# A change to a kernel

A Trainium2 kernel in raw Bass. Each change is traced through the code before it is run; then its result is given, and at the end why.

## The inputs

From the reference program:

~~~python
D_MODEL = 1024
BATCH = 1
SEQ = 256
DEPTH = 1
N_MEM = 256
EPS = 1e-6
NEG = -1e30
A_HEADS = 16
A_HEAD_DIM = 64
A_WIDTH = A_HEADS * A_HEAD_DIM
MOBA_BLOCK = 256
MOBA_TOPK = 3
MOBA_Q_CHUNK = 32
ROPE_THETA = 10000.0
B_HEADS = 8
B_KEY_DIM = 128
B_VAL_DIM = D_MODEL // B_HEADS
B_KEY_WIDTH = B_HEADS * B_KEY_DIM
B_VAL_WIDTH = B_HEADS * B_VAL_DIM
HGRN_CHUNK = 64
X_HEADS = 4
X_HEAD_DIM = D_MODEL // X_HEADS
FFN_HIDDEN = ((8 * D_MODEL + 3 * 256 - 1) // (3 * 256)) * 256
IN_WIDTHS = (A_WIDTH, A_WIDTH, A_WIDTH, B_KEY_WIDTH, B_KEY_WIDTH, B_VAL_WIDTH, B_VAL_WIDTH, D_MODEL, D_MODEL)
IN_WIDTH = A_WIDTH * 3 + B_KEY_WIDTH * 2 + B_VAL_WIDTH * 2 + D_MODEL * 2
DEPTH_2 = 2
N_MIXERS = 4
HEAD_DIM = 64
Q_BLOCK = 128
D_FF = 2816
NEG_2 = -1e30
FORCE = 1e9
NSA_HQ = 16
NSA_HKV = 4
CMP_BLOCK = 32
CMP_STRIDE = 16
CMP_HIDDEN = 256
SEL_BLOCK = 64
SEL_TOPK = 16
NSA_WINDOW = 512
NSA_IN = NSA_HQ * HEAD_DIM + 6 * NSA_HKV * HEAD_DIM + 3 * NSA_HQ
DIFF_H = 8
GDN_H = 8
def setup_inputs(seed=0):
    out = dict(first_inputs(seed))
    for name, value in second_inputs(seed + 1).items():
        if name != "x":
            out[name + "_2"] = value
    return out
def setup_inputs(seed=0):
    import zlib
    import numpy as np
    out = dict(_drawn_inputs(seed))
    spreads = {}
    factors = {'norm_mix_g': 3.833,
     'hgrn_norm_g': 5.602,
     'norm_x_g': 8.0,
     'norm_mem_g': 8.0,
     'norm_ffn_g': 2.885,
     'ffn1_norm_2': 4.095,
     'mix_norm_2': 2.791,
     'ffn2_norm_2': 5.061,
     'nsa_q_norm_2': 8.0,
     'nsa_k_norm_2': 8.0,
     'nsa_cmp_pos_2': 7.91,
     'diff_q_norm_2': 5.183,
     'diff_k_norm_2': 6.27,
     'diff_subln_2': 6.478}
    for name, (base, spread) in spreads.items():
        noise = np.random.default_rng([zlib.crc32(name.encode()), seed]).standard_normal(out[name].shape)
        drawn = base * np.exp(spread * noise) if base else spread * noise
        out[name] = __import__('jax').numpy.asarray(drawn.astype(out[name].dtype))
    for name, factor in factors.items():
        out[name] = (out[name] * factor).astype(out[name].dtype)
    return out
~~~

## The kernel

This version passes the check below. Parts that the changes do not touch are left out, as marked.

~~~python
import math
from contextlib import ExitStack
import numpy as np
import concourse.bass as bass
from concourse import mybir
D = 1024
S = 256
FF = 2816
EPS = 1e-6
NEG = -1e30
LAM_INIT = 0.8 - 0.6 * math.exp(-0.3 * 1)
PCOLS = {}
def _pcols():
    at = 0
# ... lines 15 to 24 left out
CCOLS = {}
def _ccols():
    at = 0
# ... lines 28 to 38 left out
def constants():
    c = np.zeros((128, NCON), np.float32)
    def put(name, a):
        at, n = CCOLS[name]
# ... lines 43 to 48 left out
    dist = np.concatenate([p[:, None] - p[None, :], 128 + p[:, None] - np.arange(256)[None, :]], 1)
# ... lines 50 to 56 left out
def compressed_constants():
# ... lines 58 to 60 left out
    bias = np.where(dc >= 0, -sl * dc, NEG)
# ... lines 62 to 68 left out
class Signal:
    def __init__(self, sem, step=1):
        self.sem, self.step, self.n, self.at = sem, step, 0, {}
    def tick(self, key):
        self.n += self.step
        self.at[key] = self.n
        return self.sem
class Queue:
    def __init__(self, e, counting):
        self.e, self.counting, self.seen = e, counting, {}
    def wait_ge(self, signal, key):
        value = signal.at.get(key, 0) if self.counting else signal.at[key]
        if self.seen.get(signal.sem, 0) < value:
            self.seen[signal.sem] = value
            self.e.wait_ge(signal.sem, value)
# ... lines 84 to 87 left out
LAGS = {"moba": 2, "nsa": 5, "diff": 4}
MAPS = {"moba": 16, "nsa": 32, "diff": 16}
WIN = {"b": 16, "qb": 12, "qa": 0, "ka": 4, "va": 8, "ib": 20, "og": 24, "ga": 28, "gb": 32}
ORDER = [(g, n) for n in range(4) for g in ("b", "qb")] + [(g, n) for g in ("qa", "ka", "va", "ib", "og", "ga", "gb") for n in range(4)]
LEVEL_PE = {16: 7, 18: 0, 19: 1, 21: 2, 22: 3, 24: 4, 25: 5, 27: 6}
LEVEL_PUT = {s + 1: lv for s, lv in LEVEL_PE.items()}
# ... lines 94 to 101 stand in the diff
        for i in ids:
            units.append(((name, i), A[src or name][i], 2048, False))
    def ffn(w_in, w_out):
        for c in range(11):
            add(w_in, (c, 11 + c))
        for i in range(16):
# ... lines 108 to 133 left out
def program(nc, A, out):
# ... lines 135 to 140 left out
    X = mybir.AxisListType.X
    add, sub, mult, amax = ALU.add, ALU.subtract, ALU.mult, ALU.max
# ... lines 143 to 155 left out
    with ctx:
# ... lines 157 to 168 left out
        HT = sb("HT", [128, 8, S])
# ... lines 170 to 172 left out
        SB = sb("SB", [128, 4, 384])
        PT = sb("PT", [128, 3, 384])
        TMP = sb("TMP", [128, 3, 512])
        STAT = sb("STAT", [128, 768])
        NA, NB = 4, 5
# ... lines 178 to 182 left out
        with nc.sbuf_tensor("XS", [128, 2, 2048], f32r) as XS:
# ... lines 184 to 187 left out
        FB = sb("FB", [128, NB * 2048 + 1024 + 2048])
        EA = FB[:, NB * 2048:NB * 2048 + 3072]
# ... lines 190 to 193 left out
        banks = [ctx.enter_context(nc.psum_tensor(f"bank{i}", [128, 512], f32)) for i in range(8)]
# ... lines 195 to 202 left out
        scored = signal("scored")
        posed = signal("posed")
        weighed = signal("weighed")
# ... lines 206 to 223 left out
        p_norm = signal("p_norm")
        sqd = signal("sqd")
        decay = signal("decay")
        expd = signal("expd")
        pt_done = signal("pt")
# ... lines 229 to 243 left out
        roped = signal("roped")
# ... lines 245 to 250 left out
        scaled = signal("scaled")
        maxed = signal("maxed")
        recip = signal("recip")
        diag_p = signal("diag_p")
        pair = signal("pair")
# ... lines 256 to 268 left out
        def stat(name, n):
            if name not in stat_of:
                stat_of[name] = stat_at[0]
                stat_at[0] += n
                assert stat_at[0] <= 768, "STAT"
            return STAT[:, stat_of[name]:stat_of[name] + n]
        def F(i):
            if i == 0:
                return F0
            return FA[:, (i - 1) * 2048:i * 2048] if i <= NA else FB[:, (i - 1 - NA) * 2048:(i - NA) * 2048]
        def tiles(ap, t):
            return ap.rearrange("p (k t) -> p k t", t=t)
# ... lines 281 to 285 left out
        def par(name, i=None):
            at, n = PCOLS[name]
            return PAR[:, at:at + n] if i is None else PAR[:, at + i:at + i + 1]
        def con(name):
            at, n = CCOLS[name]
            return CON[:, at:at + n]
# ... lines 292 to 299 left out
        def head(buf, h):
            b = h % 2 * 64
            return tiles(buf, 256)[b:b + 64, h // 2, :]
        ident, ones64, ones128 = con("ident"), con("ones64"), con("ones128")
        eps = con("eps")
        QA, KA, VA, GA, BT, KB, IB, OG, QB = [F(i) for i in range(1, 10)]
        OA, GB = QA, HT[:, :, :].rearrange("p k t -> p (k t)")
        OB, MB, MEM = QB, OG, IB
        KX, VX, QX = F(9), F(7), F(3)
        PX, PXT = tiles(F(4), 512), tiles(F(8), 512)
        ROOTS = [F0[:, 1024:1536], F0[:, 1536:2048]]
        R1, ACC, SQA, RR = F0[:, 0:264], F0[:, 264:776], F0[:, 776:1288], F0[:, 1288:1544]
        ACC2, SQB = F(1)[:, 0:512], F(1)[:, 512:1024]
# ... lines 313 to 316 left out
        SQX, SQM = F(3), F(9)
# ... lines 318 to 320 left out
        QN, VN, CMP, BLK = F(1), F(3), F(9), F(5)[:, 0:960]
        kd = [tiles(F(2)[:, n * 1024:n * 1024 + 1024], 256) for n in range(2)]
        vn = [tiles(VN[:, n * 512:n * 512 + 512], 256) for n in range(2)]
        CC, W2 = F0[:, 264:1224], F0[:, 1224:1480].rearrange("p (b k d) -> p b k d", b=2, k=2)
        SC, PCT = F0[:, 1480:1960], tiles(E0, 256)
        KC, K2 = F(6)[:, 1280:1408], F(6)[:, 1408:1536]
        HID = F(6)[:, 320:576].rearrange("p (k h n) -> p k h n", k=2, n=32)
        X1, X2 = F(6)[:, 1024:1144], F(6)[:, 1152:1272]
        PC, BDV = F(7)[:, 0:1024], F(7)[:, 1024:2048].rearrange("p (h r c) -> p h r c", h=4, r=2)
        CIN, KR1 = F(8)[:, 0:1024], F(8)[:, 1024:1536]
# ... lines 331 to 343 stand in the diff
            return i // 8, i % 8 // 4, i // 8 * 4 + i % 4
        def slope(name, i):
            return {"moba": lambda: 1.0, "nsa": lambda: NSLOPE[nsa_map(i)[2]], "diff": lambda: DSLOPE[i // 2]}[name]()
        def heavy(name, i):
            return name != "diff" or i % 2 == 1
        gates = stat("gates", 96)
        gv = gates.rearrange("p (j h c) -> p j h c", j=2, c=3)
        lam4 = stat("lam", 4)
        ncol = stat("ncol", 2)
        BANK = {}
        def in_bank(key):
            return banks[BANK[key]][:, :]
        def pt_slot(name, i):
            return {"moba": i, "nsa": 16 + i, "diff": 48 + i // 2}[name] % 3
        def pt_former(name, i):
            at = {"moba": i, "nsa": 16 + i, "diff": 48 + i // 2}[name] - 3
            if at < 0:
                return None
            return ("moba", at) if at < 16 else ("nsa", at - 16) if at < 48 else ("diff", 2 * (at - 48) + 1)
        BEFORE = {"x": "w_out", "ffn": "wo_x", "ffn1_0": "ffn", "mix_0": "ffn1_0", "ffn2_0": "nsa", "ffn1_1": "ffn2_0",
                  "mix_1": "ffn1_1", "ffn2_1": "diff"}
        fgg = stat("fgg", 8)
        def gain(stage, k):
            return fgg[:, k:k + 1] if stage == "ffn1_0" else par(GAIN.get(stage, stage), k)
# ... lines 368 to 372 left out
        def tensor(e, counting):
# ... lines 374 to 378 left out
            def take(kind, key):
                i = kinds[kind][turn[kind] % len(kinds[kind])]
                turn[kind] += 1
                for s, k in emptied.pop(i, ()):
                    q.wait_ge(s, k)
                BANK[key] = i
                return banks[i]
            def empties(key, *events):
                emptied[BANK[key]] = events
            def mm(o, l, r, start=True, stop=True):
                return e.matmul(o, l, r, start=start, stop=stop)
# ... lines 390 to 415 left out
            def unit_N(name, c, n, x, x_name, pieces, events, kind="main"):
                bs = [banks[BANK[name, c, "rows", j]] if n else take(kind, (name, c, "rows", j)) for j in range(2)]
# ... lines 418 to 451 left out
            def norm_sum(stage):
                b = take("aux", ("norm", stage))
                q.wait_ge(small["con"], 0)
# ... lines 455 to 462 left out
                empties(("norm", stage), (rinv, stage))
            def ffn(stage, w_in, w_out):
# ... lines 465 to 471 left out
                for m in range(8):
                    b = take("main", (w_out, "sum", m))
# ... lines 474 to 479 left out
                        t.then_inc(used.tick(u), 1)
                    empties((w_out, "sum", m), (hrow, (stage, m)))
            def scores(name, i, qh, kh, ready):
                b = take("aux", (name, "s", i))
                for s, k in ready:
                    q.wait_ge(s, k)
# ... lines 486 to 491 stand in the diff
                for c in range(3):
# ... lines 493 to 506 stand in the diff
                p = PT[:, pt_slot(name, i), :]
                q.wait_ge(pt_done, (name, i))
                mm(o, v(0), p[:, 0:256], start, False)
                mm(o[:, 128:256], v(1), p[:, 256:384], False, stop).then_inc(weighed.tick((name, i)), 1)
            def sum_squares(key, ones, *events, squares=SQ):
                b = take("aux", key)
                q.wait_ge(squared, key)
                mm(b[:, :], ones, squares).then_inc(summed.tick(key), 1)
                empties(key, *events)
            xT = two(XR)
            def first_unit():
                name = ("w_in", 16)
                b = take("main", name)
                w = tiles(WH[:, 0, :], 256), tiles(WL[:, 0, :], 256)
                q.wait_ge(lo_done, "first half")
# ... lines 522 to 528 left out
                empties(name, (rscaled, ("b", 0)))
            def first_units(g, n):
                if (g, n) == ("b", 0):
                    first_unit()
                elif g in ("qa", "ka"):
                    unit_T(("w_in", WIN[g] + n), xT, "mix", 8, (swapped, (g, n, 3)), (cosd, (g, n)))
                elif g in ("va", "ib"):
# ... lines 536 to 556 stand in the diff
                    for n in range(4):
                        at = (4 * g + n) * 128
                        t = mm(b[:, n * 128:n * 128 + 128], lhs[:, at:at + 128], rhs[:, at:at + 128])
                    t.then_inc(leveled.tick((lv, g)), 1)
                    empties(("level", lv, g), (copied, ("level", lv, g)) if lv in BLOCKS else (put, (lv, g)))
            def hgrn(s):
                if s == 16:
# ... lines 564 to 572 left out
                if s == 28:
# ... lines 574 to 576 left out
                    for g in range(2):
                        b = take("aux", ("rest", g))
# ... lines 579 to 597 left out
                if s in (32, 33):
                    for g in (2 * s - 64, 2 * s - 63):
                        b = take("aux", ("ob2", g))
                        q.wait_ge(squared, ("ob2", g))
                        mm(b[:, :], ones128, TMP[:, g % 2 * 2, :]).then_inc(summed.tick(("ob2", g)), 1)
# ... lines 603 to 638 left out
            def cross_turn(h):
                b = take("aux", ("xt", h))
                q.wait_ge(p_norm, ("x", h, 1))
# ... lines 642 to 647 left out
            def cross_out(h):
                b = take("aux", ("xo", h))
                q.wait_ge(pt_done, ("x", h))
# ... lines 651 to 722 left out
            def compressed_scores(G):
                q.wait_ge(normed, ("q", G))
                q.wait_ge(cmp_v, "kc")
                for odd in range(2):
                    b = take("aux" if odd else "one", ("sc", G, odd))
                    for j in range(2):
                        for n in range(2):
                            at = j * 30 + n * 15
# ... lines 731 to 765 left out
            for i in range(39):
# ... lines 767 to 773 left out
                if 0 <= i - 7 < 32:
                    G, n, h = nsa_map(i - 7)
                    rows, at = h % 2 * 64, h % 4 // 2 * 256
# ... lines 777 to 856 left out
                    weigh("diff", i - 7, b[:, h % 2 * 256:h % 2 * 256 + 256], lambda s: tiles(VD, D)[:, s, h * 128:h * 128 + 128])
# ... lines 858 to 882 left out
        def scalar(e, counting):
            q = Queue(e, counting)
            split = [0]
            def ahead(n):
                while split[0] < min(n, len(UNITS)):
# ... lines 888 to 895 left out
                    e.activation(split_at(u, cols)[0], RAW[:, u % NRAW, 0:cols], ACT.Copy).then_inc(hi_done.tick(u), 1)
            def asked(name, less=0):
                ahead(U[name] + NW - less)
            def norm_hi(stage, k, src):
                q.wait_ge(small["par"], 0)
                e.activation(two(XN[stage])[0][:, k, :], src, ACT.Copy, scale=gain(stage, k)).then_inc(xhi.tick((stage, k)), 1)
            def chunk_hi(stage, k):
# ... lines 903 to 911 left out
                if stage == "ffn1_0":
                    for m in (k - 1, k):
                        e.activation((SQB if n else ACC2)[:, m % 2 * 256:m % 2 * 256 + 256], HT[:, m, :], ACT.Square, scale=par("final_g", m)).then_inc(
                            sqd.tick((stage, "g", m)), 1)
                e.activation(SQA if n else ACC, HT[:, k - 1:k + 1, :].rearrange("p k t -> p (k t)"), ACT.Square).then_inc(sqd.tick((stage, n)), 1)
            def rsqrt_mean(stage):
                n = 260 if stage in WITH_COLS else 256
                b, r = in_bank(("norm", stage)), RN[stage][:, 0:n]
                q.wait_ge(small["con"], 0)
                q.wait_ge(ssq, stage)
                if stage == "ffn1_0":
                    e.activation(RR, b[:, 0:256], ACT.Ln, bias=eps, scale=0.125).then_inc(ln_done.tick("final"), 1)
                    q.wait_ge(ln_done, "final")
                    e.activation(r, RR, ACT.Exp, scale=-1.0).then_inc(rstd.tick("final2"), 1)
                    q.wait_ge(cols, "final")
                    e.activation(r, r, ACT.Ln, bias=eps, scale=0.125).then_inc(ln_done.tick("final2"), 1)
                    q.wait_ge(cols, "final2")
                    e.activation(r, r, ACT.Exp, scale=-0.5).then_inc(rinv.tick(stage), 1)
                    e.activation(RR, RR, ACT.Exp, scale=-0.5).then_inc(rstd.tick("final"), 1)
                    return
                e.activation(r, b[:, 0:n], ACT.Ln, bias=eps, scale=0.125).then_inc(ln_done.tick(stage), 1)
                q.wait_ge(ln_done, stage)
                e.activation(r, r, ACT.Exp, scale=-0.5).then_inc(rinv.tick(stage), 1)
            def high_part(key, src, buf, at, n):
                e.activation(buf[:, 0, at:at + n], src, ACT.Copy).then_inc(xhi.tick(key), 1)
            def sigmoid(key, dst, src=None):
                src = dst if src is None else src
                e.activation(dst, src, ACT.Exp, scale=-1.0).then_inc(sig1.tick(key), 1)
                q.wait_ge(sig1, key)
                e.activation(dst, dst, ACT.Ln, bias=con("one")[:, 0:1]).then_inc(sig2.tick(key), 1)
                q.wait_ge(sig2, key)
                e.activation(dst, dst, ACT.Exp, scale=-1.0).then_inc(gated.tick(key), 1)
            def copy(key, dst, src):
                e.activation(dst, src, ACT.Copy).then_inc(copied.tick(key), 1)
            def rows_copy(name, c, key, dst, stage):
                asked((name, 2 * c))
                asked((name, 2 * c + 1))
                for j in range(2):
                    q.wait_ge(*((used, U[(name, 2 * c + 1)]) if j else (rows0, (name, c))))
                    q.wait_ge(rinv, stage)
                    e.activation(dst(j), in_bank((name, c, "rows", j)), ACT.Copy, scale=r_col(stage, j)).then_inc(copied.tick((*key, j)), 1)
# ... lines 953 to 956 left out
            def rows_root(key, dst, former):
# ... lines 958 to 960 left out
                e.activation(dst, in_bank(key), ACT.Ln, bias=eps).then_inc(ln_done.tick(key), 1)
                q.wait_ge(ln_done, key)
                e.activation(dst, dst, ACT.Exp, scale=-0.5).then_inc(rstd.tick(key), 1)
# ... lines 964 to 968 left out
            def ffn(stage, w_in, w_out, after):
# ... lines 970 to 972 left out
                for c in range(11):
                    asked((w_in, c))
                    asked((w_in, 11 + c))
                    o = half(F(3), c % 4)
# ... lines 977 to 979 left out
                    high_part((stage, "act", c), half(F(4), c % 4), XF, c * 512, 512)
# ... lines 981 to 983 left out
                    asked((w_out, 2 * m + 1))
                    if after:
                        chunk_hi(after, m)
            def scores(name, i):
                s, st = slot(name, i), stat((name, i), 4)
                for n, (a, z) in enumerate(((0, 128), (128, 384))):
# ... lines 990 to 995 stand in the diff
                    q.wait_ge(weighed, pt_former(name, i))
                e.activation(PT[:, pt_slot(name, i), :], in_bank((name, "t", i))[:, 0:384], ACT.Copy).then_inc(
                    pt_done.tick((name, i)), 1)
            e.dma_start(PAR[:, :], A["par"]).then_inc(small["par"].tick(0), 16)
            e.preload_act_table_set("natural_log_exp_and_others")
            for k in range(8):
# ... lines 1002 to 1004 left out
            e.activation(WH[:, 0, 0:1024], RAW[:, 0, 0:1024], ACT.Copy).then_inc(hi_done.tick("first half"), 1)
            q.wait_ge(raw[0], 0)
            e.activation(WH[:, 0, 1024:2048], RAW[:, 0, 1024:2048], ACT.Copy).then_inc(hi_done.tick(0), 1)
# ... lines 1008 to 1010 left out
            l0, l1 = stat("l0", 8), stat("l1", 8)
            for n, x in enumerate((l0, l1)):
                q.wait_ge(lb_done, n)
                e.activation(x, x, ACT.Exp).then_inc(lb_exp.tick(n), 1)
            def first(g, n):
                if g in ("b", "ga", "gb", "og", "qb"):
                    q.wait_ge(rscaled, (g, n))
                    o = half({"b": BT, "og": OG, "ga": GA, "gb": GB, "qb": QB}[g], n)
                    if g in ("og", "qb"):
                        if n >= 2:
                            q.wait_ge({"qb": qb_done, "og": og_done}[g], n - 2)
                        elif g == "og":
                            q.wait_ge(roped, ("ka", 3))
# ... lines 1024 to 1026 left out
                if g in ("qa", "ka"):
                    i = {"qa": 0, "ka": 4}[g] + n
                    q.wait_ge(used, U[("w_in", i)])
                    if n >= 2:
                        q.wait_ge(roped, (g, n - 2))
                    elif g == "qa":
                        q.wait_ge(qb_done, 2 + n)
                    else:
                        q.wait_ge(roped, ("qa", 2 + n))
                    for c in range(4):
                        src = in_bank(("w_in", i))[(c ^ 1) * 32:(c ^ 1) * 32 + 32, :]
                        e.activation(TMP[c * 32:c * 32 + 32, n % 2, :], src, ACT.Copy).then_inc(swapped.tick((g, n, c)), 1)
            def second(g, n):
                if g == "b":
                    o = half(BT, n)
                    q.wait_ge(fg_done, (n, 1))
                    e.activation(half(KB, n), o, ACT.Identity, scale=-1.0, bias=con("one")[:, 0:1]).then_inc(kb_done.tick(n), 1)
# ... lines 1044 to 1053 left out
            def prepare(lv):
# ... lines 1055 to 1057 left out
                e.activation(QK, QK, ACT.Exp).then_inc(decay.tick(lv), 1)
            def first_units(s, g, n):
                if s == 8:
                    for m, (dst, src) in enumerate(((SIN, F(2)[:, 512:768]), (COS, F(2)[:, 0:256]))):
                        q.wait_ge(table_v, m)
                        if m == 0:
                            e.activation(dst, src, ACT.Sin, scale=con("sign")).then_inc(table.tick("sin"), 1)
                        else:
                            e.activation(dst, src, ACT.Sin, scale=-1.0, bias=con("halfpi")).then_inc(table.tick("cos"), 1)
                    e.preload_act_table_set("natural_log_exp_and_others")
                asked(("w_in", WIN[g] + n))
                if s in LEVEL_PUT and LEVEL_PUT[s] in BLOCKS:
                    products(LEVEL_PUT[s])
                if s - 1 in LEVEL_DECAY:
                    prepare(LEVEL_DECAY[s - 1])
                follow(None if g in ("va", "ib") else (g, n))
                if s == 0:
                    rsqrt_mean("mix")
# ... lines 1076 to 1092 stand in the diff
                    q.wait_ge(leveled, (lv, g))
                    b4 = in_bank(("level", lv, g)).rearrange("p (h b c) -> p h b c", h=2, b=2)
                    for a, n in BLOCKS[lv]:
                        rows, at = slice(a, a + n), slice(a + n, a + 2 * n)
                        copy(("level", lv, g), SHb[rows, 2 * g:2 * g + 2, 0:3:2, at], b4[rows, :, :, at])
            def hgrn(s):
                if s == 26:
# ... lines 1100 to 1102 left out
                    e.activation(o3[:, :, 1, :], b3[:, :, 1, :], ACT.Exp).then_inc(decay.tick(("rest", 1)), 1)
                    q.wait_ge(level_v, ("rest", "e"))
                    e.activation(o3[:, :, 0, :], o3[:, :, 0, :], ACT.Exp).then_inc(decay.tick(("rest", 0)), 1)
                if s in (32, 33):
                    for g in (2 * s - 64, 2 * s - 63):
# ... lines 1108 to 1111 left out
                        e.activation(r, in_bank(("ob2", g)), ACT.Ln, bias=eps).then_inc(ln_done.tick(("ob2", g)), 1)
                        q.wait_ge(ln_done, ("ob2", g))
                        e.activation(r, r, ACT.Exp, scale=-0.5).then_inc(rstd.tick(("ob2", g)), 1)
                if s in (31, 32):
                    for g in (2 * s - 62, 2 * s - 61):
# ... lines 1117 to 1120 left out
                        e.activation(TMP[:, g % 2 * 2, :], half(OB, g), ACT.Square).then_inc(squared.tick(("ob2", g)), 1)
# ... lines 1122 to 1126 left out
            for s, (g, n) in enumerate(ORDER):
# ... lines 1128 to 1133 left out
                for i in MOBA_STEPS.get(s, ()):
                    moba(i)
# ... lines 1136 to 1139 left out
            for j in range(8):
                asked(("w_br_hgrn", j) if j < 4 else ("wkv_x", j - 4))
                if j < 4:
                    if j == 0:
                        q.wait_ge(small["mem"], 0)
                        q.wait_ge(used, U[("w_in", 35)])
                    for k in (2 * j, 2 * j + 1):
                        norm_hi("mem", k, tiles(MEM, 256)[:, k, :])
                    if j == 0:
                        q.wait_ge(parts, ("ob", 7))
# ... lines 1150 to 1156 stand in the diff
                for n in {5: (0, 1), 6: (2,), 7: (3,)}.get(j, ()):
                    q.wait_ge(pair, ("moba", 2 * n + 1))
                    high_part(("oa", n), half(OA, n), XS, n * 512, 512)
            for n in range(4):
                asked(("w_br_attn", n))
                for k in (2 * n, 2 * n + 1):
# ... lines 1163 to 1170 left out
            def cross_exp(h):
                st, b = stat(("x", h), 4), in_bank(("xs", h))
                q.wait_ge(xmax, (h, 1))
                for j in range(2):
                    e.activation(PX[:, h, j * 256:j * 256 + 256], b[:, j * 256:j * 256 + 256], ACT.Exp, bias=st[:, j:j + 1],
                                 scale=1.0 / 16, accum_out=st[:, 2 + j:3 + j]).then_inc(expd.tick(("x", h, j)), 1)
            def cross_scale(h):
                st = stat(("x", h), 4)
                q.wait_ge(recip, ("x", h))
                for j in range(2):
                    p = PX[:, h, j * 256:j * 256 + 256]
                    e.activation(p, p, ACT.Copy, scale=st[:, 2 + j:3 + j]).then_inc(p_norm.tick(("x", h, j)), 1)
# ... lines 1183 to 1194 left out
            for h in range(4):
# ... lines 1196 to 1198 left out
                e.activation(PXT[:, h, :], in_bank(("xt", h))[:, :], ACT.Copy).then_inc(pt_done.tick(("x", h)), 1)
# ... lines 1200 to 1226 left out
            def nsa_values(n):
                q.wait_ge(used, U[("nsa_w_in", 7 + 2 * n)])
                for j in range(2):
                    e.activation(vn[n][:, j, :], in_bank(("nsa_w_in", 7 + 2 * n))[:, j * 256:j * 256 + 256], ACT.Copy,
                                 scale=r_col("mix_0", j)).then_inc(copied.tick(("vn", n, j)), 1)
            def gelu(n):
                q.wait_ge(cmp_v, ("g4", n))
                e.activation(X2, X2, ACT.Exp).then_inc(cmp_act.tick(("gelu", n)), 1)
            def out_hi(G):
                q.wait_ge(cmp_pe, ("out", G))
                q.wait_ge(weighed, ("nsa", 8 * G + 7))
# ... lines 1238 to 1243 left out
            for j in range(2):
                e.activation(gates[:, j * 48:j * 48 + 48], in_bank(("nsa_gate", 0))[:, j * 48:j * 48 + 48], ACT.Exp,
                             scale=ncol[:, j:j + 1]).then_inc(sig1.tick(("gate", j)), 1)
            q.wait_ge(sig1, ("gate", 1))
            e.activation(gates, gates, ACT.Ln, bias=con("one")[:, 0:1]).then_inc(sig2.tick("gate"), 1)
            q.wait_ge(sig2, "gate")
            e.activation(gates, gates, ACT.Exp, scale=-1.0).then_inc(gated.tick("gate"), 1)
# ... lines 1251 to 1371 left out
        def vector(e, counting):
            q = Queue(e, counting)
            split = [0]
            def ahead(n):
                while split[0] < min(n, len(UNITS)):
# ... lines 1377 to 1383 left out
                    e.tensor_tensor(lo, RAW[:, u % NRAW, 0:cols], hi.bitcast(f32), sub).then_inc(lo_done.tick(u), 1)
            def asked(name, less=0):
                ahead(U[name] + NW - less)
            def norm_lo(stage, k, src):
                hi, lo = two(XN[stage])
                q.wait_ge(xhi, (stage, k))
                e.scalar_tensor_tensor(lo[:, k, :], src, gain(stage, k), hi[:, k, :].bitcast(f32), mult, sub).then_inc(parts.tick((stage, k)), 1)
# ... lines 1391 to 1409 left out
            def scale(key, u, dst, stage):
# ... lines 1411 to 1413 left out
            def low_part(key, src, buf, at, n):
                q.wait_ge(xhi, key)
                e.tensor_tensor(buf[:, 1, at:at + n], src, buf[:, 0, at:at + n].bitcast(f32), sub).then_inc(parts.tick(key), 1)
# ... lines 1417 to 1422 left out
            def add_block(stage, k, src, factor, before):
# ... lines 1424 to 1428 left out
                else:
                    e.scalar_tensor_tensor(h, src, factor, h, mult, add).then_inc(hrow.tick((stage, k)), 1)
# ... lines 1431 to 1448 left out
            def ffn(stage, w_in, w_out, before, after, factor):
# ... lines 1450 to 1471 left out
                for m in range(8):
# ... lines 1473 to 1475 left out
                    add_block(stage, m, in_bank((w_out, "sum", m))[:, 0:256], factor, before)
                    if after:
                        chunk_lo(after, m)
            def scores(name, i):
                s, b, st = slot(name, i), in_bank((name, "s", i)), stat((name, i), 4)
                q.wait_ge(scored, (name, i))
                if former(name, i) >= 0:
                    j = former(name, i)
                    q.wait_ge(posed, (name, j if heavy(name, j) else j + 1))
                if name == "moba":
                    e.scalar_tensor_tensor(s, b[:, 0:384], 0.125, con("causal"), mult, add).then_inc(scaled.tick((name, i)), 1)
                else:
                    e.scalar_tensor_tensor(s, b[:, 0:384], 0.125 / slope(name, i), con("dist"), mult, sub).then_inc(scaled.tick((name, i)), 1)
                q.wait_ge(scaled, (name, i))
                for n, (a, z) in enumerate(((0, 128), (128, 384))):
                    e.tensor_reduce(st[:, n:n + 1], s[:, a:z], X, amax, negate=True).then_inc(maxed.tick((name, i, n)), 1)
# ... lines 1492 to 1497 stand in the diff
                e.reciprocal(r, r).then_inc(recip.tick((name, i)), 1)
                q.wait_ge(recip, (name, i))
                if factor is not None:
                    e.tensor_tensor(r, r, factor, mult).then_inc(recip.tick((name, i, "f")), 1)
                    q.wait_ge(recip, (name, i, "f"))
                if name == "moba":
                    return
                if i >= 8:
                    j = i - 8
                    q.wait_ge(posed, (name, j if heavy(name, j) else j + 1))
                dg = tiles(DIAGS[name][i % 8], 128)
                for j in range(2):
                    e.tensor_scalar(dg[:, j, :], ident, r[:, j:j + 1], None, mult).then_inc(diag_p.tick((name, i, j)), 1)
# ... lines 1511 to 1513 left out
            q.wait_ge(hi_done, "first half")
            e.tensor_tensor(WL[:, 0, 0:1024], RAW[:, 0, 0:1024], WH[:, 0, 0:1024].bitcast(f32), sub).then_inc(lo_done.tick("first half"), 1)
            q.wait_ge(hi_done, 0)
            e.tensor_tensor(WL[:, 0, 1024:2048], RAW[:, 0, 1024:2048], WH[:, 0, 1024:2048].bitcast(f32), sub).then_inc(lo_done.tick(0), 1)
# ... lines 1518 to 1524 left out
            e.tensor_tensor(lb, par("lb0"), par("lb1"), amax).then_inc(lb_done.tick("max"), 1)
            q.wait_ge(lb_done, "max")
            e.tensor_tensor(l0, par("lb0"), lb, sub).then_inc(lb_done.tick(0), 1)
            e.tensor_tensor(l1, par("lb1"), lb, sub).then_inc(lb_done.tick(1), 1)
# ... lines 1529 to 1531 left out
            e.reciprocal(l1, l1).then_inc(lb_done.tick("recip"), 1)
            q.wait_ge(lb_done, "recip")
# ... lines 1534 to 1536 left out
            def tables(part):
# ... lines 1538 to 1541 left out
                if part == 0:
# ... lines 1543 to 1545 left out
                    e.tensor_copy(ang, QA[:, 0:256].bitcast(i32)).then_inc(table_v.tick("a"), 1)
                    q.wait_ge(table_v, "a")
                    e.tensor_scalar(ang, ang, con("invf"), None, mult).then_inc(table_v.tick("b"), 1)
# ... lines 1549 to 1551 left out
                    e.tensor_scalar(kk, kk, 12582912.0, None, sub).then_inc(table_v.tick("d"), 1)
# ... lines 1553 to 1560 left out
                e.tensor_scalar(rr, rr, 3.141592, -3.141592, ALU.min, amax).then_inc(table_v.tick(0), 1)
                q.wait_ge(table_v, 0)
                e.scalar_tensor_tensor(ang, rr, -1.0, rr, mult, amax).then_inc(table_v.tick(1), 1)
# ... lines 1564 to 1569 left out
            def first(g, n):
# ... lines 1571 to 1583 left out
            def second(g, n):
# ... lines 1585 to 1591 left out
                if g == "qb":
                    o = half(QB, n)
                    q.wait_ge(gated, ("qb", n))
                    e.scalar_tensor_tensor(o, o, 128.0 ** -0.5, TMP[:, n % 2, :], mult, mult).then_inc(qb_done.tick(n), 1)
                if g in ("qa", "ka"):
# ... lines 1597 to 1600 left out
                    e.tensor_tensor(o, o, TMP[:, n % 2, :], add).then_inc(roped.tick((g, n)), 1)
                if g == "og":
                    o = half(OG, n)
                    q.wait_ge(gated, ("og", n))
                    e.tensor_tensor(o, o, TMP[:, n % 2, :], mult).then_inc(og_done.tick(n), 1)
            behind, further = [], []
            def follow(now=None):
                if behind:
                    first(*behind[0])
# ... lines 1610 to 1613 left out
            def scans(n):
                q.wait_ge(logf, n)
                q.wait_ge(small["con"], 0)
                for m in range(4):
                    oo = half(BT, n)[:, m * 128:m * 128 + 128]
                    e.tensor_tensor_scan(oo, con("one"), oo, 0.0, mult, add).then_inc(scan.tick((n, m)), 1)
            def first_units(s, g, n):
                if s in (5, 7):
                    tables(s // 7)
                follow(None if g in ("va", "ib") else (g, n))
# ... lines 1624 to 1639 stand in the diff
                q.wait_ge(msk_done, 0)
                if lv != 7:
                    q.wait_ge(copied, ("level", 1, 3))
                for g in range(4):
                    q.wait_ge(leveled, (lv, g))
                    e.copy_predicated(SHb[:, 2 * g:2 * g + 2, 0:3:2, :], mask,
# ... lines 1646 to 1649 left out
            def level_decay(lv):
# ... lines 1651 to 1662 left out
                e.tensor_tensor(o4[:, :, 1, :], b4[:, :, 1, :], bm, sub).then_inc(level_v.tick((lv, "d")), 1)
                e.tensor_tensor(o4[:, :, 0, :], bm, b4[:, :, 0, :], sub).then_inc(level_v.tick((lv, "e")), 1)
# ... lines 1665 to 1671 left out
            def hgrn(s):
# ... lines 1673 to 1677 left out
                if s == 26:
                    end = b3[:, :, 0, 127:128].to_broadcast([128, 8, 128])
                    q.wait_ge(leveled, (5, 3))
                    e.tensor_tensor(o3[:, :, 0, :], end, b3[:, :, 0, :], sub).then_inc(level_v.tick(("rest", "e")), 1)
# ... lines 1682 to 1700 left out
            for s, (g, n) in enumerate(ORDER):
# ... lines 1702 to 1709 left out
                for i in MOBA_STEPS.get(s, ()):
                    moba(i)
# ... lines 1712 to 1718 left out
            for j in range(8):
# ... lines 1720 to 1722 left out
                        norm_lo("mem", k, tiles(MEM, 256)[:, k, :])
                    if j == 1:
                        q.wait_ge(sqd, "mem")
                        q.wait_ge(hgrn_o, 3)
                        add_up(SQM, "mem")
                if 1 <= j <= 4:
# ... lines 1729 to 1735 stand in the diff
                    low_part(("oa", n), half(OA, n), XS, n * 512, 512)
            scale(("kx", 3), U[("wkv_x", 3)], half(KX, 3), "mem")
            for n in range(4):
                asked(("w_br_attn", n))
                for m in range(2):
                    k = 2 * n + m
# ... lines 1742 to 1751 left out
            for n in range(4):
                asked(("wq_x", n))
                if n:
                    scale(("qx", n - 1), U[("wq_x", n - 1)], half(QX, n - 1), "x")
            def cross_max(h):
                st, b = stat(("x", h), 4), in_bank(("xs", h))
                q.wait_ge(cross, ("s", h))
                e.tensor_reduce(st[:, 0:2], tiles(b[:, :], 256), X, amax, negate=True).then_inc(xmax.tick((h, 0)), 1)
                q.wait_ge(xmax, (h, 0))
                e.tensor_scalar(st[:, 0:2], st[:, 0:2], 1.0 / 16, None, mult).then_inc(xmax.tick((h, 1)), 1)
            def cross_recip(h):
                st = stat(("x", h), 4)
                q.wait_ge(expd, ("x", h, 1))
                e.reciprocal(st[:, 2:4], st[:, 2:4]).then_inc(recip.tick(("x", h)), 1)
# ... lines 1766 to 1800 left out
            def blocks(n, a2):
                c5 = CMP[:, n * 1024:n * 1024 + 1024].rearrange("p (h s r) -> p h s r", h=4, r=16)
                blk = BLK.rearrange("p (i h n) -> p i h n", h=4, n=15)
                at = PCOLS["pos_k" if n == 0 else "pos_v"][0]
# ... lines 1805 to 1824 left out
            def gelu(n):
# ... lines 1826 to 1828 left out
                e.reciprocal(X2, X2).then_inc(cmp_v.tick(("g6", n)), 1)
# ... lines 1830 to 1838 left out
            def compressed_max(G):
                at = G * 120
# ... lines 1841 to 1852 left out
                e.tensor_tensor(s8, s8, bc(m, 15, 2), sub).then_inc(cmp_v.tick(("sub", G)), 1)
            def compressed_weights(G):
                at = G * 120
# ... lines 1856 to 1928 left out
                e.tensor_tensor(lam4[:, 2:3], lam4[:, 1:2], lam4[:, 0:1], sub).then_inc(lam_v.tick("diff"), 1)
# ... lines 1930 to 2052 left out
def layout(i):
# ... lines 2054 to 2066 left out
    def posed(p):
# ... lines 2068 to 2108 left out
~~~

## The check

Each version is built for the chip and then run in the instruction-level simulator with its race detector on. The run must end, and the outputs must be finite and agree with the reference within bounds. A version can fail by a data race, a semaphore race, a deadlock, NaN or inf, wrong values, a read of memory that it has not written, or a refusal by the build. The simulator fills memory that was never written with NaN and refuses most reads of bytes that still belong to an earlier tile.

## Change 1, to the kernel above

~~~diff
--- before.py
+++ after.py
@@ -94,8 +94,7 @@
 LEVEL_DECAY = {16: 0, 17: 1, 19: 2, 20: 3, 22: 4, 23: 5, 25: 6}
 LEVEL_QK = {17: 0, 18: 1, 20: 2, 21: 3, 23: 4, 24: 5, 26: 6}
 BLOCKS = {0: ((0, 64),), 1: ((0, 32), (64, 32))}
-MOBA_STEPS = {29: (0, 1), 30: (2,), 31: (3, 4), 32: (5,), 33: (6, 7), 34: (8,), 35: (9, 10), 36: (11,), 37: (12, 13),
-              **{s: (s - 24,) for s in range(38, 44)}}
+MOBA_STEPS = {29: (0,), 30: (1,), 32: (2,), 33: (3,), 35: (4,), 36: (5,), 38: (6,), 39: (7,), 41: (8,), 42: (9,), 43: (10,)}
 def weight_units(A):
     units = []
     def add(name, ids, src=None):
@@ -331,13 +330,22 @@
         HR = F(8)[:, 1024:2048].rearrange("p (k h g n) -> p k h g n", k=2, h=4, n=32)
         QD, KD, VD, OD = F(1), F(2), F(3), F(4)
         LAM, RS_O = F(5)[:, 256:512], F(5)[:, 512:1024]
-        SLOTS = {"moba": [SB[:, n, :] for n in range(4)],
+        SLOTS = {"moba": [SB[:, n, :] for n in range(4)] + [F(5)[:, n * 384:n * 384 + 384] for n in range(4)],
                  "nsa": [SB[:, n, :] for n in range(4)] + [F(5)[:, 960 + n * 384:1344 + n * 384] for n in range(2)],
                  "diff": [SB[:, n, :] for n in range(4)] + [F(6)[:, n * 384:n * 384 + 384] for n in range(4)]}
-        DIAGS = {"nsa": [F(4)[:, n * 256:n * 256 + 256] for n in range(8)],
+        LATER = {"moba": F(5), "nsa": F(5)[:, 960:1728], "diff": F(6)}
+        DIAGS = {"moba": [F(6)[:, n * 256:n * 256 + 256] for n in range(8)],
+                 "nsa": [F(4)[:, n * 256:n * 256 + 256] for n in range(8)],
                  "diff": [F(7)[:, n * 256:n * 256 + 256] for n in range(8)]}
         def slot(name, i):
             return SLOTS[name][i % len(SLOTS[name])]
+        def pair_slots(name, p):
+            at = 2 * p % len(SLOTS[name])
+            if at < 4:
+                return SB[:, at:at + 2, :]
+            return tiles(LATER[name][:, (at - 4) * 384:(at - 2) * 384], 384)
+        def pair_stat(name, p):
+            return tiles(stat((name, "pair", p), 8), 4)
         def former(name, i):
             return i - len(SLOTS[name])
         def nsa_map(i):
@@ -486,6 +494,24 @@
                 mm(b[:, 0:128], qh(0), kh[:, 0:128])
                 mm(b[:, 128:384], qh(1), kh).then_inc(scored.tick((name, i)), 1)
                 empties((name, "s", i), (scaled, (name, i)))
+            def score_pair(name, p, qh, kh, ready):
+                bs = [take("aux", (name, "s", 2 * p + n)) for n in range(2)]
+                for s, k in ready:
+                    q.wait_ge(s, k)
+                for n, b in enumerate(bs):
+                    mm(b[:, 0:128], qh(2 * p + n, 0), kh(2 * p + n)[:, 0:128])
+                for n, b in enumerate(bs):
+                    mm(b[:, 128:384], qh(2 * p + n, 1), kh(2 * p + n)).then_inc(scored.tick((name, 2 * p + n)), 1)
+                for n in range(2):
+                    empties((name, "s", 2 * p + n), (scaled, (name, 2 * p + n)))
+            def weigh_pair(name, p, o, v, start=True, stop=True):
+                ps = [PT[:, pt_slot(name, 2 * p + n), :] for n in range(2)]
+                q.wait_ge(pt_done, (name, 2 * p))
+                q.wait_ge(pt_done, (name, 2 * p + 1))
+                for n in range(2):
+                    mm(o(2 * p + n), v(2 * p + n, 0), ps[n][:, 0:256], start, False)
+                for n in range(2):
+                    mm(o(2 * p + n)[:, 128:256], v(2 * p + n, 1), ps[n][:, 256:384], False, stop).then_inc(weighed.tick((name, 2 * p + n)), 1)
             def turn_over(name, i):
                 b = take("aux", (name, "t", i))
                 terms = [i - 1, i] if name == "diff" else [i]
@@ -493,14 +519,10 @@
                     o = b[:, c * 128:c * 128 + 128]
                     for n, m in enumerate(terms):
                         s = slot(name, m)[:, c * 128:c * 128 + 128]
-                        if name == "moba":
-                            q.wait_ge(p_norm, (name, m, 1))
-                            t = e.transpose(o, s, ident)
-                        else:
-                            q.wait_ge(expd, (name, m, 1))
-                            q.wait_ge(diag_p, (name, m, 1))
-                            d = DIAGS[name][m % 8]
-                            t = mm(o, s, d[:, (128 if c else 0):(256 if c else 128)], n == 0, n == len(terms) - 1)
+                        q.wait_ge(expd, (name, m, 1))
+                        q.wait_ge(diag_p, (name, m, 1))
+                        d = DIAGS[name][m % 8]
+                        t = mm(o, s, d[:, (128 if c else 0):(256 if c else 128)], n == 0, n == len(terms) - 1)
                 t.then_inc(posed.tick((name, i)), 1)
                 empties((name, "t", i), (pt_done, (name, i)))
             def weigh(name, i, o, v, start=True, stop=True):
@@ -536,21 +558,19 @@
                     unit_N("w_in", WIN[g] // 2 + n // 2, n % 2, xT, "mix", 8, lambda j: (copied, (g, n // 2, j)))
                 else:
                     unit_T(("w_in", WIN[g] + n), xT, "mix", 8, (rscaled, (g, n)))
-            def moba(i):
-                if 0 <= i < 16:
-                    scores("moba", i, lambda j: head(QA, i)[:, j * 128:j * 128 + 128], head(KA, i), [(roped, ("ka", 3))])
-                if 0 <= i - 3 < 16:
-                    turn_over("moba", i - 3)
-                h = i - 4
-                if 0 <= h < 16:
-                    if h % 2 == 0:
-                        take("open", ("moba", "o", h // 2))
-                        empties(("moba", "o", h // 2), (pair, ("moba", h // 2)))
-                    rows = h % 2 * 64
+            def moba(p):
+                if p < 8:
+                    score_pair("moba", p, lambda i, j: head(QA, i)[:, j * 128:j * 128 + 128], lambda i: head(KA, i), [(roped, ("ka", 3))])
+                if 0 <= p - 3:
+                    b = take("open", ("moba", "o", p - 3))
+                    empties(("moba", "o", p - 3), (pair, ("moba", p - 3)))
                     for c in range(2):
                         q.wait_ge(copied, ("va", c, 1))
-                    weigh("moba", h, in_bank(("moba", "o", h // 2))[rows:rows + 64, 0:256],
-                          lambda s: tiles(VA, D)[:, s, h * 64:h * 64 + 64])
+                    weigh_pair("moba", p - 3, lambda h: b[h % 2 * 64:h % 2 * 64 + 64, 0:256],
+                               lambda h, s: tiles(VA, D)[:, s, h * 64:h * 64 + 64])
+                if 0 <= p - 2 < 8:
+                    turn_over("moba", 2 * p - 4)
+                    turn_over("moba", 2 * p - 3)
             def products(lv, lhs, rhs):
                 for g in range(4):
                     b = take("aux", ("level", lv, g))
@@ -990,6 +1010,14 @@
                     q.wait_ge(maxed, (name, i, n if name == "moba" else 1))
                     e.activation(s[:, a:z], s[:, a:z], ACT.Exp, scale=slope(name, i), bias=st[:, n:n + 1], accum_out=st[:, 2 + n:3 + n]).then_inc(
                         expd.tick((name, i, n)), 1)
+            def score_pair(name, p):
+                st = pair_stat(name, p)
+                q.wait_ge(maxed, (name, "pair", p))
+                for n in range(2):
+                    s = slot(name, 2 * p + n)
+                    for j, (a, z) in enumerate(((0, 128), (128, 384))):
+                        e.activation(s[:, a:z], s[:, a:z], ACT.Exp, scale=slope(name, 2 * p + n), bias=st[:, n, j:j + 1],
+                                     accum_out=st[:, n, 2 + j:3 + j]).then_inc(expd.tick((name, 2 * p + n, j)), 1)
             def turn_over(name, i):
                 q.wait_ge(posed, (name, i))
                 if pt_former(name, i) is not None:
@@ -1076,17 +1104,12 @@
                 if g in ("va", "ib") and n % 2:
                     c = n // 2
                     rows_copy("w_in", WIN[g] // 2 + c, (g, c), lambda j: tiles({"va": VA, "ib": IB}[g], D)[:, j, c * 512:c * 512 + 512], "mix")
-            def moba(i):
-                if 0 <= i - 3 < 16:
-                    turn_over("moba", i - 3)
-                if 0 <= i < 16:
-                    scores("moba", i)
-                if 0 <= i - 1 < 16:
-                    m = i - 1
-                    s, r = slot("moba", m), stat(("moba", m), 4)[:, 2:4]
-                    q.wait_ge(recip, ("moba", m))
-                    for n, (a, z) in enumerate(((0, 128), (128, 384))):
-                        e.activation(s[:, a:z], s[:, a:z], ACT.Copy, scale=r[:, n:n + 1]).then_inc(p_norm.tick(("moba", m, n)), 1)
+            def moba(p):
+                if 0 <= p - 2 < 8:
+                    turn_over("moba", 2 * p - 4)
+                    turn_over("moba", 2 * p - 3)
+                if p < 8:
+                    score_pair("moba", p)
             def products(lv):
                 q.wait_ge(put, (7, 3))
                 for g in range(4):
@@ -1150,7 +1173,7 @@
                         e.activation(SQM, MEM, ACT.Square).then_inc(sqd.tick("mem"), 1)
                 if j == 5:
                     rsqrt_mean("mem")
-                for i in MOBA_STEPS[36 + j]:
+                for i in MOBA_STEPS.get(36 + j, ()):
                     moba(i)
                 if j == 5:
                     q.wait_ge(used, U[("w_br_hgrn", 3)])
@@ -1492,6 +1515,40 @@
                 if name != "moba":
                     q.wait_ge(maxed, (name, i, 1))
                     e.tensor_scalar(st[:, 0:2], st[:, 0:2], slope(name, i), None, mult).then_inc(maxed.tick((name, i, 1)), 1)
+            def score_pair(name, p):
+                s2, st = pair_slots(name, p), pair_stat(name, p)
+                if 2 * p >= len(SLOTS[name]):
+                    q.wait_ge(posed, (name, 2 * p - len(SLOTS[name]) + 1))
+                for n in range(2):
+                    i = 2 * p + n
+                    q.wait_ge(scored, (name, i))
+                    b = in_bank((name, "s", i))[:, 0:384]
+                    if name == "moba":
+                        e.scalar_tensor_tensor(s2[:, n, :], b, 0.125, con("causal"), mult, add).then_inc(scaled.tick((name, i)), 1)
+                    else:
+                        e.scalar_tensor_tensor(s2[:, n, :], b, 0.125 / slope(name, i), con("dist"), mult, sub).then_inc(scaled.tick((name, i)), 1)
+                q.wait_ge(scaled, (name, 2 * p + 1))
+                for j, (a, z) in enumerate(((0, 128), (128, 384))):
+                    e.tensor_reduce(st[:, :, j], s2[:, :, a:z], X, amax, negate=True).then_inc(maxed.tick((name, "pair", p)), 1)
+                if name == "moba":
+                    return
+                q.wait_ge(maxed, (name, "pair", p))
+                for n in range(2):
+                    e.tensor_scalar(st[:, n, 0:2], st[:, n, 0:2], slope(name, 2 * p + n), None, mult).then_inc(maxed.tick((name, "pair", p)), 1)
+            def settle_pair(name, p, factor=None, first=0):
+                r = pair_stat(name, p)[:, :, 2:4]
+                q.wait_ge(expd, (name, 2 * p + 1, 1))
+                e.reciprocal(r, r).then_inc(recip.tick((name, p)), 1)
+                q.wait_ge(recip, (name, p))
+                if factor is not None:
+                    e.tensor_tensor(r[:, first:2, :], r[:, first:2, :], factor, mult).then_inc(recip.tick((name, p, "f")), 1)
+                    q.wait_ge(recip, (name, p, "f"))
+                if p >= 4:
+                    q.wait_ge(posed, (name, 2 * p - 7))
+                for n in range(2):
+                    dg = tiles(DIAGS[name][(2 * p + n) % 8], 128)
+                    for j in range(2):
+                        e.tensor_scalar(dg[:, j, :], ident, r[:, n, j:j + 1], None, mult).then_inc(diag_p.tick((name, 2 * p + n, j)), 1)
             def settle(name, i, factor=None):
                 r = stat((name, i), 4)[:, 2:4]
                 q.wait_ge(expd, (name, i, 1))
@@ -1624,16 +1681,15 @@
                 asked(("w_in", WIN[g] + n))
                 if 3 <= s < 11 and s % 2:
                     scans((s - 3) // 2)
-            def moba(i):
-                if 0 <= i < 16:
+            def moba(p):
+                if p < 8:
                     q.wait_ge(small["con"], 0)
-                    scores("moba", i)
-                if 0 <= i - 1 < 16:
-                    settle("moba", i - 1)
-                h = i - 4
-                if 0 <= h < 16 and h % 2 == 1:
-                    q.wait_ge(weighed, ("moba", h))
-                    e.tensor_copy(tiles(OA, 256)[:, h // 2, :], in_bank(("moba", "o", h // 2))[:, 0:256]).then_inc(pair.tick(("moba", h // 2)), 1)
+                    score_pair("moba", p)
+                if 0 <= p - 3:
+                    q.wait_ge(weighed, ("moba", 2 * p - 5))
+                    e.tensor_copy(tiles(OA, 256)[:, p - 3, :], in_bank(("moba", "o", p - 3))[:, 0:256]).then_inc(pair.tick(("moba", p - 3)), 1)
+                if 0 <= p - 1 < 8:
+                    settle_pair("moba", p - 1)
             def products(lv):
                 mask = bc(bc(MSK[:, lv, :], 2, 1), 2, 1)
                 q.wait_ge(zeroed, "sh")
@@ -1729,7 +1785,7 @@
                     branch_b(j - 1)
                 if j >= 5:
                     scale(("kx", j - 5), U[("wkv_x", j - 5)], half(KX, j - 5), "mem")
-                for i in MOBA_STEPS[36 + j]:
+                for i in MOBA_STEPS.get(36 + j, ()):
                     moba(i)
                 for n in {5: (0, 1), 6: (2,), 7: (3,)}.get(j, ()):
                     q.wait_ge(pair, ("moba", 2 * n + 1))
~~~

### Trace

1. Hunks in order.
 - MOBA_STEPS: eleven steps, p = 0..10, at s = 29, 30, 32, 33, 35, 36, 38, 39, 41, 42, 43.
 - SLOTS["moba"]: four more 384-column slots in F(5). DIAGS["moba"]: eight 256-column pieces of F(6). New LATER, pair_slots, pair_stat.
 - Tensor: score_pair (two "aux" banks), weigh_pair (one "open" bank). turn_over loses its moba transpose branch and uses a diagonal matmul. moba(p) runs scores, weigh p-3, turn p-2.
 - Scalar: score_pair; moba loses the p_norm scaling; `MOBA_STEPS.get(36 + j, ())`.
 - Vector: score_pair, settle_pair, moba(p), and the same `.get`.

2. Slot views. pair_slots for p=0 and p=1 gives SB[:, 0:2] and SB[:, 2:4]. p=2 has at=4, so F(5) columns 0:768; p=3 has at=6, so 768:1536. SLOTS[4..7] start at 0, 384, 768 and 1152, so the views agree. p=4 returns to SB 0:2. F(5) has 2048 columns, the use ends at 1536, and the diagonals take 8*256 = 2048 of F(6), exactly filling it.

3. Stat space. 16 heads of 4 columns were 64; 8 pairs of 8 are 64. The `<= 768` assertion sees no growth from these. pair_stat is [128,2,4]; `st[:, :, j]` is [128,2], and the reduce of [128,2,128] or [128,2,256] over X gives that shape. `st[:, n, 2 + j:3 + j]` is [128,1], legal as accumulator output and bias.

4. Arithmetic. The diagonal matmul gives out[k,q] = s[q,k]*r[q]. c=0 is query block 0 and takes d[:, 0:128]; c=1,2 are query block 1 and take d[:, 128:256]. settle_pair writes dg[:, j] from `r[:, n, j:j+1]`, the reciprocal of the accumulated sum of the same block. That replaces the removed Copy with scale. Moba has one term, so start and stop are both true. The matmul moves F(5), F(6) and SB operands in roles that diff already gives SB, F(6) and F(7), and nsa gives F(5), so the tensors' types are usable together.

5. Vector waits within score_pair. Both scaled writes finish before `q.wait_ge(scaled, (name, 2 * p + 1))`, then two reduces tick one key twice. Could the scalar queue meet only the first? tick stores the last value in `at`, and the counting pass leaves the second tick's value there; if scalar is built after vector, `at` again holds the second. Within vector, moba returns before any wait on that key. Scalar therefore waits for both reduces, and its in-place Exp cannot overtake a read.

6. settle_pair. It waits `expd (name, 2p+1, 1)`, the fourth tick of the pair on a strict FIFO engine. The reciprocal is in place, followed by a wait on recip before its result serves as scalar operand; that wait is needed, since the Trainium skill's VectorE perf modes page says the DRAIN does not protect a same-engine read after write. It is present. Key ("moba", p) no longer meets ("moba", i) from settle, as moba does not call settle.

7. Slot reuse. p=4 writes SB 0:2 after `posed 2*4-8+1 = 1`. Turning heads 0 and 1 happens at p=2, and posed(1) covers posed(0). The diagonals for p=4 go to DIAGS[0], [1] after `posed 2*4-7 = 1`. p=7 waits posed(7), turned at p=5. All reads come before the rewrites.

8. PT, three slots. At p=5 scalar turns heads 6 and 7: head 6 into slot 0, former head 3; head 7 into slot 1, former head 4. weighed(3) is from PE p=4. weighed(4) is from PE p=5, whose weigh_pair stands before turn_over in the tensor code. That weigh needs pt_done(4) and pt_done(5), made by scalar at p=4. No cycle. Had the turn stood first, scalar's wait would still only need the later weigh, but PE could stop on banks; the printed order avoids the question.

9. Trip p=2 over all queues. PE: scores 4,5; turn 0,1 waits diag_p(0) and (1), which vector made at p=1 in settle_pair(0). Scalar: waits posed(0), posed(1), then maxed pair 2. Vector: scored 4,5, then settle_pair(1) on expd(3,1) from scalar p=1. At p=3 PE weighs pair 0 with pt_done(1) from scalar p=2, and vector waits weighed(1), then copies. Last trips: p=9 turns 14,15; p=10 weighs pair 7; `p - 1 < 8` stops settling after p=8. Every wait points at an earlier or same-step event without a loop.

10. Banks. The size of kinds["aux"] is not printed. With two, score_pair(p) takes both, turn_over(2p-4) waits scaled(2p) and the next waits scaled(2p+1); vector gives both after posed from step p-2. The next score_pair waits pt_done(2p-4), which needs posed(2p-4) and, from p=4 on, weighed(2p-7), made at step p-1. No deadlock. With three or more the same events rotate. A pair needs two distinct banks; one aux bank would break it, but nothing printed shows that, and a separate kind "one" exists.

11. Interleaved PSUM groups. weigh_pair starts rows 0:64, then rows 64:128, of one bank, then accumulates. Can the second start clear the first's bits? The Trainium skill's PSUM page limits the clear to the bank times the quadrants written: 0,1 against 2,3. They are disjoint. In score_pair heads 2p and 2p+1 lie on row tiles 0 and 64 but write different banks, so the row-tile bank rule is kept.

12. F(5) is BT and F(6) is KB. The first diagonal write is vector at s=30, the first F(5) slot write at s=32. Printed users of BT: scans by s=9, level decays to s=25, "rest" at s=26. second("b") writes KB early. PE products end with level 6 at s=27, "rest" matmuls at s=28. Vector at s=30 first waits scored(2),(3), which follows all PE work issued before, and expd, which follows earlier scalar work. So any of those reads is ordered. Lines 579-597, 313-316 and 318-320 are not shown; a later BT or KB reader there cannot be judged. The step-31 and 32 printed work uses OB = F(9), TMP and ROOTS in F0.

13. SB slot 3 is first written at s=30 rather than 31. Printed hgrn work names SHb and other buffers, none of it SB; unseen lines stay open.

14. Consumers. j=5 (s=41) waits pair 3, made at p=6; j=6 waits pair 5, made at p=8; j=7 waits pair 7, made at p=10, s=43, before the wait in the same trip. OA chunk p-3 overlays QA chunk p-3, whose scores were read three trips earlier and are ordered by weighed.

15. Missing keys 37 and 40: the scalar and vector loops both received `.get`. The tensor loop's call stands in left-out lines and cannot be checked; an unguarded lookup would stop the build.

16. Weighing: no fault follows from the printed lines. The riskiest access is the diagonal write into KB at s=30, closed as far as visible by the scored and expd waits after PE's work to s=28. Residual risks are unseen BT/KB readers and the tensor loop's lookup. The forecast is a pass.

Verdict before the run: it passes the check (chance of passing: 75 in 100).

### Result

The version failed with a data race.

~~~text
RaceCondition: Single-core race (core 0)
WRITE(XS) without proper synchronization with prior op READ(FB) which is PE instruction #1880, but this WRITE is only synchronized with PE instructions through #1823.
Prior Instruction I-8157 :  PE Matmult wait:S[s_diag_p]>=10 out=[dt.float32@bank5_set:[[512, 128], [1, 128]]] in=[dt.float32@FB_set+3072:[[13312, 128], [1, 128]], dt.float32@FB_set:[[13312, 128], [1, 128]]] start_tensor_calc=True stop_tensor_calc=True tile_size=(128, 128) tile_position=(0, 0) 
Current Instruction I-1241 : ACT Activation out=[dt.float32r@XS_set:[[4096, 128], [1, 256]]] in=[dt.float32@FB_set+8192:[[13312, 128], [1, 256]], 0, 1, 0] func=ActivationFunctionType.Copy  update:S[s_xhi]++1
~~~

## Trying a fix

PE #1880 reads `FB_set+3072` and `FB_set`: columns 1024 of F(6) and 0 of F(5), so `DIAGS["moba"][4]` and slot 4. It turns head 4 (`diag_p` 10) at p=4, s=35. The ACT Copy reads FB+8192, the first OB chunk, and writes XS. XS's `with` ends before FB is allocated, so XS likely lies over F(5) and F(6), 4096 columns. ACT is ordered only through PE #1823. The `SLOTS["moba"]` and `DIAGS["moba"]` lines set this off. A wait would not do, because XS holds the "ob" and "oa" parts while turns run to s=42. The repair needs other storage: four slots in SB, and diagonals in KA chunks 0 and 1, dead once pair 1 is scored. PE must then turn pair p-2 before scoring pair p, and the reuse waits must follow the smaller counts.

~~~diff
--- before.py
+++ after.py
@@ -331,9 +331,9 @@
         QD, KD, VD, OD = F(1), F(2), F(3), F(4)
         LAM, RS_O = F(5)[:, 256:512], F(5)[:, 512:1024]
-        SLOTS = {"moba": [SB[:, n, :] for n in range(4)] + [F(5)[:, n * 384:n * 384 + 384] for n in range(4)],
+        SLOTS = {"moba": [SB[:, n, :] for n in range(4)],
                  "nsa": [SB[:, n, :] for n in range(4)] + [F(5)[:, 960 + n * 384:1344 + n * 384] for n in range(2)],
                  "diff": [SB[:, n, :] for n in range(4)] + [F(6)[:, n * 384:n * 384 + 384] for n in range(4)]}
-        LATER = {"moba": F(5), "nsa": F(5)[:, 960:1728], "diff": F(6)}
-        DIAGS = {"moba": [F(6)[:, n * 256:n * 256 + 256] for n in range(8)],
+        LATER = {"nsa": F(5)[:, 960:1728], "diff": F(6)}
+        DIAGS = {"moba": [F(2)[:, n * 256:n * 256 + 256] for n in range(2)],
                  "nsa": [F(4)[:, n * 256:n * 256 + 256] for n in range(8)],
                  "diff": [F(7)[:, n * 256:n * 256 + 256] for n in range(8)]}
@@ -522,5 +522,5 @@
                         q.wait_ge(expd, (name, m, 1))
                         q.wait_ge(diag_p, (name, m, 1))
-                        d = DIAGS[name][m % 8]
+                        d = DIAGS[name][m % len(DIAGS[name])]
                         t = mm(o, s, d[:, (128 if c else 0):(256 if c else 128)], n == 0, n == len(terms) - 1)
                 t.then_inc(posed.tick((name, i)), 1)
@@ -560,6 +560,4 @@
                     unit_T(("w_in", WIN[g] + n), xT, "mix", 8, (rscaled, (g, n)))
             def moba(p):
-                if p < 8:
-                    score_pair("moba", p, lambda i, j: head(QA, i)[:, j * 128:j * 128 + 128], lambda i: head(KA, i), [(roped, ("ka", 3))])
                 if 0 <= p - 3:
                     b = take("open", ("moba", "o", p - 3))
@@ -572,4 +570,6 @@
                     turn_over("moba", 2 * p - 4)
                     turn_over("moba", 2 * p - 3)
+                if p < 8:
+                    score_pair("moba", p, lambda i, j: head(QA, i)[:, j * 128:j * 128 + 128], lambda i: head(KA, i), [(roped, ("ka", 3))])
             def products(lv, lhs, rhs):
                 for g in range(4):
@@ -1544,8 +1544,8 @@
                     e.tensor_tensor(r[:, first:2, :], r[:, first:2, :], factor, mult).then_inc(recip.tick((name, p, "f")), 1)
                     q.wait_ge(recip, (name, p, "f"))
-                if p >= 4:
-                    q.wait_ge(posed, (name, 2 * p - 7))
+                if 2 * p >= len(DIAGS[name]):
+                    q.wait_ge(posed, (name, 2 * p - len(DIAGS[name]) + 1))
                 for n in range(2):
-                    dg = tiles(DIAGS[name][(2 * p + n) % 8], 128)
+                    dg = tiles(DIAGS[name][(2 * p + n) % len(DIAGS[name])], 128)
                     for j in range(2):
                         e.tensor_scalar(dg[:, j, :], ident, r[:, n, j:j + 1], None, mult).then_inc(diag_p.tick((name, 2 * p + n, j)), 1)
~~~

Moba no longer touches F(5) or F(6), so the XS write has nothing of moba's to meet. The first diagonal write follows `scored` of head 3, after every read of KA chunks 0 and 1. Each later pair waits for the former pair's `posed`, which PE gives before its new scores, so no wait circles back. No storage is added. Risks are an unseen writer of F(2) before s=43, bank rotation under the new order, and a second hidden race. Chance of passing: 77 in 100.

The patched version passed the check.

The run confirms that moving moba's slots and diagonals off `F(5)` and `F(6)` cures the race; the patched version was not run on a chip. It gives up four slots, six diagonal places and scoring pair p before turning pair p-2. "PE must then turn pair p-2 before scoring pair p" is unproven: with enough "aux" banks, unprinted, scoring could come first. That `F(2)` stays free until s=43 rested on left-out lines.

## Why change 1 failed

Bytes freed by one tensor can belong to the next: the `with nc.sbuf_tensor(...)` block closes before `FB = sb(...)`, so a piece of `FB` that shares bytes with the earlier tensor is free only while that tensor's data is not in use. Before the change moba scores stayed in `SB` and were scaled in place.

A chip would be harmed too: the Trainium skill's architecture overview says engines run in parallel and unsynchronised access to the same memory is a real hazard. Not run.

The trace in hindsight. Step 12 went wrong. It treated `F(5)` and `F(6)` only as `BT` and `KB` and looked for late users under those names. It assumed that no other tensor shares the bytes.

Step 14 met the `XS` writes, since it followed the `pair` wait in front of `high_part(("oa", n), half(OA, n), XS, n * 512, 512)`, but checked only the source side. If the two bases coincide, as the message suggests, n = 0, 1 at s=41 write `F(5)` columns 0:1024. Head 14's slot is 768:1152, written at s=39 and read by PE at p=9, s=42. Live scores would be lost there too (not run). Step 16 was therefore wrong: it found no fault in the printed lines and took the write into `KB` at s=30 for the riskiest access, where the reported race is on `XS` bytes.

The counts in steps 2, 7 and 8 hold for the version traced. The open point in step 15, the tensor loop's lookup, did not fail: the patched version leaves it as it was.

To carry over. When scratch data moves into a reused buffer, list every tensor whose bytes it shares, including one allocated in a `with` block that closes before the buffer is allocated. Then compare both lifetimes step by step.
